# A change to a kernel

A Trainium2 kernel in Tile. Each change is traced through the code before it is run; then its result is given, and at the end why.

## The inputs

From the reference program:

~~~python
D_MODEL = 1024
BATCH = 1
SEQ = 1024
DEPTH = 1
GRID_W = 64
HEAD_DIM = 64
NA_HEADS = 8
NA_KH_MAX = 8
NA_KW = 16
NA_WIDTH = NA_HEADS * HEAD_DIM
SWA_Q_HEADS = 8
SWA_KV_HEADS = 2
SWA_WINDOW = 128
SWA_BLOCK = 128
SWA_Q_WIDTH = SWA_Q_HEADS * HEAD_DIM
SWA_KV_WIDTH = SWA_KV_HEADS * HEAD_DIM
ROPE_THETA = 500000.0
ROPE_DIM = HEAD_DIM // 4
D_FF = 4 * D_MODEL
IN_WIDTH = 3 * NA_WIDTH + SWA_Q_WIDTH + 2 * SWA_KV_WIDTH + 2 * D_MODEL
IN_SPLITS = [
    NA_WIDTH,
    2 * NA_WIDTH,
    3 * NA_WIDTH,
    3 * NA_WIDTH + SWA_Q_WIDTH,
    3 * NA_WIDTH + SWA_Q_WIDTH + SWA_KV_WIDTH,
    3 * NA_WIDTH + SWA_Q_WIDTH + 2 * SWA_KV_WIDTH,
    3 * NA_WIDTH + SWA_Q_WIDTH + 2 * SWA_KV_WIDTH + D_MODEL,
]
DEEPNORM_ALPHA = (2.0 * DEPTH) ** 0.25
DEEPNORM_BETA = (8.0 * DEPTH) ** -0.25
LN_EPS = 1e-5
MASK_VALUE = -1e30
kernel_name = "hybrid_natten_swa_gated_deepnorm_encoder"
_drawn_inputs = setup_inputs
def setup_inputs(seed: int = 0) -> dict:
    key = jax.random.key(seed)
    ks = jax.random.split(key, 24)
    f32 = jnp.float32
    beta = DEEPNORM_BETA
    def nrm(k, shape, scale):
        return jax.random.normal(k, shape, f32) * scale
    col_scale = jnp.concatenate([
        jnp.ones((2 * NA_WIDTH,), f32), jnp.full((NA_WIDTH,), beta, f32),
        jnp.ones((SWA_Q_WIDTH + SWA_KV_WIDTH,), f32), jnp.full((SWA_KV_WIDTH,), beta, f32),
        jnp.ones((2 * D_MODEL,), f32)])
    w_in = nrm(ks[1], (DEPTH, D_MODEL, IN_WIDTH), D_MODEL ** -0.5) * col_scale
    return {
        "x": jax.random.normal(ks[0], (BATCH, SEQ, D_MODEL), f32),
        "ln0_g": 1.0 + nrm(ks[2], (D_MODEL,), 0.05),
        "ln0_b": nrm(ks[3], (D_MODEL,), 0.02),
        "w_in": w_in,
        "b_in": nrm(ks[4], (DEPTH, IN_WIDTH), 0.02),
        "na_rpb": nrm(ks[5], (DEPTH, NA_HEADS, 2 * NA_KH_MAX - 1, 2 * NA_KW - 1), 0.1),
        "swa_sink": nrm(ks[6], (DEPTH, SWA_Q_HEADS), 0.5),
        "w_branch_na": nrm(ks[7], (DEPTH, NA_WIDTH, D_MODEL), NA_WIDTH ** -0.5 * beta),
        "w_branch_swa": nrm(ks[8], (DEPTH, SWA_Q_WIDTH, D_MODEL), SWA_Q_WIDTH ** -0.5 * beta),
        "w_out": nrm(ks[9], (DEPTH, D_MODEL, D_MODEL), D_MODEL ** -0.5 * beta),
        "b_out": nrm(ks[10], (DEPTH, D_MODEL), 0.02),
        "ln1_g": 1.0 + nrm(ks[11], (DEPTH, D_MODEL), 0.05),
        "ln1_b": nrm(ks[12], (DEPTH, D_MODEL), 0.02),
        "w_ff1": nrm(ks[13], (DEPTH, D_MODEL, D_FF), D_MODEL ** -0.5 * beta),
        "b_ff1": nrm(ks[14], (DEPTH, D_FF), 0.02),
        "w_ff2": nrm(ks[15], (DEPTH, D_FF, D_MODEL), D_FF ** -0.5 * beta),
        "b_ff2": nrm(ks[16], (DEPTH, D_MODEL), 0.02),
        "ln2_g": 1.0 + nrm(ks[17], (DEPTH, D_MODEL), 0.05),
        "ln2_b": nrm(ks[18], (DEPTH, D_MODEL), 0.02),
    }
def setup_inputs(seed=0):
    import zlib
    import numpy as np
    out = dict(_drawn_inputs(seed))
    spreads = {}
    factors = {'ln0_b': 2.981,
     'b_in': 8.0,
     'na_rpb': 8.0,
     'swa_sink': 8.0,
     'w_branch_na': 3.9,
     'w_branch_swa': 5.052,
     'w_out': 3.07,
     'b_out': 3.455,
     'ln1_b': 2.88,
     'b_ff1': 6.77,
     'b_ff2': 3.496,
     'ln2_b': 2.908}
    for name, (base, spread) in spreads.items():
        noise = np.random.default_rng([zlib.crc32(name.encode()), seed]).standard_normal(out[name].shape)
        drawn = base * np.exp(spread * noise) if base else spread * noise
        out[name] = __import__('jax').numpy.asarray(drawn.astype(out[name].dtype))
    for name, factor in factors.items():
        out[name] = (out[name] * factor).astype(out[name].dtype)
    return out
~~~

## The kernel

This version passes the check below. Lines that stand in the diff are not repeated here, as marked.

~~~python
import math
from contextlib import ExitStack
import numpy as np
import concourse.bass as bass
import concourse.tile as tile
from concourse import mybir
from concourse._compat import with_exitstack
F32 = mybir.dt.float32
F32R = mybir.dt.float32r
AF = mybir.ActivationFunctionType
ALU = mybir.AluOpType
P = 128
D = 1024
S = 1024
NK = D // P
GW = 64
ROWS = S // GW
NCG = 8
DFF = 4096
ALPHA = 2.0 ** 0.25
EPS = 1e-5
NEG = -1e30
C_QK = 0
C_V = 8
C_QB = 12
C_KB = 16
C_VB = 17
C_G = 18
# ... lines 29 to 35 stand in the diff
                  ident_d, masks_d, rope_d, out):
    nc = tc.nc
    PE, ACT, DVE, POOL = nc.tensor, nc.scalar, nc.vector, nc.gpsimd
    def b32(ap):
        return ap.bitcast(F32)
    cp = ctx.enter_context(tc.tile_pool(name="const", bufs=1))
    r3p = ctx.enter_context(tc.tile_pool(name="r3p", bufs=1))
    r1p = ctx.enter_context(tc.tile_pool(name="r1p", bufs=1))
    wp = ctx.enter_context(tc.tile_pool(name="wp", bufs=3))
    pp = ctx.enter_context(tc.tile_pool(name="pp", bufs=2, space=bass.MemoryType.PSUM))
    dp = ctx.enter_context(tc.tile_pool(name="dp", bufs=1, space=bass.MemoryType.DRAM))
    pstags = ("mm", "s", "t", "o")
    def psum(tag):
        return pp.tile([P, 512], F32, tag=tag, name=f"ps_{tag}")
    ident = cp.tile([P, P], F32, name="ident")
    nc.sync.dma_start(ident, ident_d)
    prm = cp.tile([P, N_PAR], F32, name="prm")
    nc.scalar.dma_start(prm, par)
    snk = cp.tile([P, 2, 8], F32, name="snk")
    nc.scalar.dma_start(snk[:, 0, :], sink.partition_broadcast(P))
    mhalf = cp.tile([P, 1], F32, name="mhalf")
# ... lines 57 to 64 stand in the diff
    def ln_stats(z, pool, tag):
        st = pool.tile([P, 2, 6], F32, tag=tag + "st", name="st", bufs=2)
        mv = pool.tile([P, 4], F32, tag=tag + "mv", name="mv", bufs=3)
        for i in range(2):
            DVE.bn_stats(out=st[:, i, :], in_=z[:, i * 512:(i + 1) * 512])
        DVE.bn_aggr(out=mv[:, 0:2], in_=st)
        DVE.tensor_scalar(out=mv[:, 2:3], in0=mv[:, 1:2], scalar1=EPS, scalar2=None, op0=ALU.add)
        POOL.tensor_tensor(out=mv[:, 3:4], in0=mv[:, 2:3], in1=mhalf, op=ALU.pow)
        return mv
    def load_w(srcs):
        raw = wp.tile([P, 8, P], F32, tag="raw", name="raw", bufs=2)
        for k0, nk, c0, ncol, src in srcs:
            nc.sync.dma_start(raw[:, k0:k0 + nk, c0:c0 + ncol], src.rearrange("(k p) c -> p k c", p=P))
        return split_w(raw)
    def split_w(raw):
        hi = wp.tile([P, 8, P], F32R, tag="whi", name="whi")
        lo = wp.tile([P, 8, P], F32R, tag="wlo", name="wlo")
        ACT.copy(hi, raw)
        DVE.tensor_tensor(out=lo, in0=raw, in1=b32(hi), op=ALU.subtract)
# ... lines 84 to 112 stand in the diff
        return hT[:, part, k, :].rearrange("p (g r c) -> p r g c", g=NCG, c=8)[:, half * 8:(half + 1) * 8]
    def gemm3(ps, w, act, nk=NK, k0=0, first=True, last=True):
        hi, lo = w
        for k in range(nk):
            f, l = first and k == 0, last and k == nk - 1
# ... lines 118 to 129 stand in the diff
            vt = ap.tile([P, 512], F32, tag="vt", name="vt", bufs=1)
            ACT.activation(vt, ps, AF.Identity, bias=bias, scale=1.0)
# ... lines 132 to 143 stand in the diff
                pns = []
                st = ap.tile([P, 8], F32, tag="st", name="st", bufs=4)
                sss = []
                for i in range(2):
                    j = 2 * t + i
                    c0, c1 = max(j - 1, 0), min(j + 2, 8)
                    n = (c1 - c0) * P
# ... lines 151 to 157 stand in the diff
                if sink_h is None:
                    DVE.tensor_scalar(out=st[:, 2:4], in0=st[:, 0:2], scalar1=-0.125, scalar2=None, op0=ALU.mult)
                else:
                    DVE.tensor_scalar(out=st[:, 2:4], in0=st[:, 0:2], scalar1=snk[:, 1, sink_h:sink_h + 1],
# ... lines 162 to 168 stand in the diff
                if sink_h is not None:
                    ACT.activation(st[:, 6:8], st[:, 2:4], AF.Exp, bias=snk[:, 0, sink_h:sink_h + 1], scale=1.0)
                    DVE.tensor_tensor(out=st[:, 4:6], in0=st[:, 4:6], in1=st[:, 6:8], op=ALU.add)
                DVE.reciprocal(out=st[:, 6:8], in_=st[:, 4:6])
                for i in range(2):
                    p, n, c0 = pns[i]
                    DVE.tensor_scalar(out=p[:, :n], in0=p[:, :n], scalar1=st[:, 6 + i:7 + i], scalar2=None,
                                      op0=ALU.mult)
                order = []
                for c in range(max(2 * t - 1, 0), min(2 * t + 3, 8)):
                    for i in range(2):
                        if abs(2 * t + i - c) <= 1:
                            order.append((c, i))
                pth = ap.tile([P, 6, P], F32R, tag="pth", name="pth")
                ptl = ap.tile([P, 6, P], F32R, tag="ptl", name="ptl")
                cut = 3 if order[0][0] == 2 * t - 1 else 2
                for a, b in ((0, cut), (cut, len(order))):
                    pt = psum("t")
                    for u in range(a, b):
                        c, i = order[u]
                        p, n, c0 = pns[i]
                        PE.transpose(pt[:, (u - a) * P:(u - a + 1) * P], p[:, (c - c0) * P:(c - c0 + 1) * P], ident)
                    w = (b - a) * P
                    pv = pt[:, :w].rearrange("p (u f) -> p u f", f=P)
                    ACT.copy(pth[:, a:b, :], pv)
                    DVE.tensor_tensor(out=ptl[:, a:b, :], in0=pv, in1=b32(pth[:, a:b, :]), op=ALU.subtract)
                runs = []
                for u, (c, i) in enumerate(order):
                    if runs and runs[-1][0] == c:
                        runs[-1][2] += 1
                    else:
                        runs.append([c, u, 1, i])
                runs.sort(key=lambda r: -r[2])
# ... lines 202 to 213 stand in the diff
        return v
    def na_qk(h):
        w = load_w([(0, 8, 0, 64, w_in[:, h * 64:(h + 1) * 64]),
                    (0, 8, 64, 64, w_in[:, 512 + h * 64:512 + (h + 1) * 64])])
        q = ap.tile([P, S], F32R, tag="q", name="q", bufs=3)
        kh = ap.tile([P, S], F32R, tag="kh", name="kh")
        kl = ap.tile([P, S], F32R, tag="kl", name="kl")
        bq, bk = prm[0:64, C_QK + h:C_QK + h + 1], prm[64:P, C_QK + h:C_QK + h + 1]
        for half in range(2):
            cs = slice(half * 512, (half + 1) * 512)
            ps = psum("mm")
            gemm3(ps, w, lambda part, k: h_perm(part, k, half))
            ACT.activation(q[0:64, cs], ps[0:64, :], AF.Identity, bias=bq, scale=1.0)
            ACT.activation(kh[64:P, cs], ps[64:P, :], AF.Identity, bias=bk, scale=1.0)
            ACT.activation(kh[0:64, cs], ps[64:P, :], AF.Identity, bias=bk, scale=1.0)
            DVE.scalar_tensor_tensor(out=q[64:P, cs], in0=ps[0:64, :], scalar=bq, in1=b32(q[0:64, cs]),
                                     op0=ALU.add, op1=ALU.subtract)
            DVE.scalar_tensor_tensor(out=kl[64:P, cs], in0=ps[64:P, :], scalar=bk, in1=b32(kh[64:P, cs]),
# ... lines 232 to 239 stand in the diff
            nc.sync.dma_start(tb[r * 8:(r + 1) * 8].rearrange("p a g c -> p a (g c)"),
                                e_d[h, :, 15 - r:31 - r, :])
        POOL.tensor_scalar(out=tb, in0=tb, scalar1=8.0, scalar2=None, op0=ALU.mult)
        bm = ap.tile([P, 896], F32, tag="x1", name="bm", bufs=1)
        for o, g0, n, m in ((0, 0, 3, mk[:, 0:384]), (384, 1, 2, mk[:, 384:640]), (640, 0, 2, mk[:, 384:640])):
            for g in range(n):
                POOL.tensor_tensor(
                    out=bm[:, o + g * P:o + (g + 1) * P].rearrange("p (a c) -> p a c", c=8),
                    in0=tb[:, :, g0 + g, :],
                    in1=m[:, g * P:(g + 1) * P].rearrange("p (a c) -> p a c", c=8), op=ALU.add)
# ... lines 250 to 261 stand in the diff
            qk = na_qk(h + 1)
    def rope(ps, bias, half):
        qf = ap.tile([P, 512], F32, tag="x2", name="qf", bufs=1)
        qs = ap.tile([P, 512], F32, tag="vt", name="qs", bufs=1)
        cs = ap.tile([P, 2, 512], F32, tag="x1", name="cs", bufs=1)
        nc.scalar.dma_start(cs, rope_d[:, half])
        ACT.activation(qf, ps, AF.Identity, bias=bias, scale=1.0)
        DVE.stream_shuffle(qs, qf, SWAP)
        POOL.tensor_tensor(out=qf, in0=qf, in1=cs[:, 0, :], op=ALU.mult)
        DVE.tensor_tensor(out=qs, in0=qs, in1=cs[:, 1, :], op=ALU.mult)
        DVE.tensor_tensor(out=qf, in0=qf, in1=qs, op=ALU.add)
        return qf
    def swa_k():
        w = load_w([(0, 8, 0, P, w_in[:, 2048:2176])])
        khs = [ap.tile([P, S], F32R, tag="kh", name="kh") for _ in range(2)]
        kls = [ap.tile([P, S], F32R, tag="kl", name="kl") for _ in range(2)]
        for half in range(2):
            cs = slice(half * 512, (half + 1) * 512)
            ps = psum("mm")
            gemm3(ps, w, lambda part, k: h_nat(part, k, half))
            kf = rope(ps, prm[:, C_KB:C_KB + 1], half)
            for i in range(2):
                a, b = slice(i * 64, i * 64 + 64), slice(64 - i * 64, 128 - i * 64)
                DVE.tensor_copy(khs[i][a, cs], kf[a])
                DVE.tensor_copy(khs[i][b, cs], kf[a])
                DVE.tensor_tensor(out=kls[i][a, cs], in0=kf[a], in1=b32(khs[i][a, cs]), op=ALU.subtract)
                DVE.tensor_copy(kls[i][b, cs], b32(kls[i][a, cs]))
        return khs, kls
    def swa_q(hp):
        w = load_w([(0, 8, 0, P, w_in[:, 1536 + hp * P:1536 + (hp + 1) * P])])
        qs = [ap.tile([P, S], F32R, tag="q", name="q", bufs=3) for _ in range(2)]
        for half in range(2):
            cs = slice(half * 512, (half + 1) * 512)
            ps = psum("mm")
            gemm3(ps, w, lambda part, k: h_nat(part, k, half))
            qf = rope(ps, prm[:, C_QB + hp:C_QB + hp + 1], half)
            for i in range(2):
                a, b = slice(i * 64, i * 64 + 64), slice(64 - i * 64, 128 - i * 64)
                DVE.tensor_copy(qs[i][a, cs], qf[a])
# ... lines 301 to 320 stand in the diff
    mctx = ExitStack()
    mp = mctx.enter_context(tc.tile_pool(name="mp", bufs=2))
    for c in range(8):
        ACT.copy(oS[:, 0, c, :], oT[:, c, :])
        DVE.tensor_tensor(out=oS[:, 1, c, :], in0=oT[:, c, :], in1=b32(oS[:, 0, c, :]), op=ALU.subtract)
    mx = r3p.tile([P, 8, S], F32, tag="r3", name="mx")
    def o_na(part, k, half):
        return oS[:, part, k, half * 512:(half + 1) * 512]
    def o_swa(part, k, half):
# ... lines 330 to 346 stand in the diff
            DVE.tensor_tensor(out=sg[half], in0=pa, in1=sg[half], op=ALU.mult)
            pb = psum("o")
            gemm3(pb, wb, lambda part, k: o_swa(part, k, half), nk=4, k0=4)
            DVE.tensor_tensor(out=sg[2 + half], in0=pb, in1=sg[2 + half], op=ALU.mult)
            POOL.tensor_tensor(out=mx[:, f, half * 512:(half + 1) * 512], in0=sg[half], in1=sg[2 + half], op=ALU.add)
    mctx.close()
    wo = r1p.tile([P, 2, NK, D], F32R, tag="r1", name="wo")
    for k in range(NK):
        raw = wp.tile([P, D], F32, tag="raw", name="raw", bufs=2)
        nc.sync.dma_start(raw, w_out[k * P:(k + 1) * P, :])
        ACT.copy(wo[:, 0, k, :], raw)
# ... lines 358 to 402 stand in the diff
    acc = r3p.tile([P, NCG, D], F32, tag="r3", name="acc")
    fw = r1p.tile([P, 16, D], F32R, tag="r1", name="fw")
    ra = fp.tile([P, D], F32, name="ra")
    rb = fp.tile([P, D], F32, name="rb")
    rc = fp.tile([P, D], F32, name="rc")
    nfc = DFF // P
    def h1(part, k, half):
        return h1T[:, part, k, half * 512:(half + 1) * 512]
    def ff1(c):
        raw = wp.tile([P, 8, P], F32, tag="raw", name="raw", bufs=2)
        nc.sync.dma_start(raw, w_ff1[:, c * P:(c + 1) * P].rearrange("(k p) c -> p k c", p=P))
        s0 = 2 * (c % 4)
        hi = fw[:, s0, :].rearrange("p (k c) -> p k c", k=8)
# ... lines 416 to 423 stand in the diff
            gemm3(ps, (hi, lo), lambda part, k: h1(part, k, half))
            u = fp.tile([P, 512], F32, tag="u", name="u", bufs=1)
            ACT.activation(u, ps, AF.Relu, bias=prm[:, C_F1 + c:C_F1 + c + 1], scale=1.0)
            DVE.tensor_tensor(out=u, in0=u, in1=u, op=ALU.mult)
            ACT.copy(uh[:, cs], u)
            DVE.tensor_tensor(out=ul[:, cs], in0=u, in1=b32(uh[:, cs]), op=ALU.subtract)
        return uh, ul
    def ff2w(c):
        raw = wp.tile([P, D], F32, tag="raw", name="raw", bufs=2)
        nc.sync.dma_start(raw, w_ff2[c * P:(c + 1) * P, :])
        s0 = 8 + 2 * (c % 4)
        ACT.copy(fw[:, s0, :], raw)
        DVE.tensor_tensor(out=fw[:, s0 + 1, :], in0=raw, in1=b32(fw[:, s0, :]), op=ALU.subtract)
# ... lines 437 to 487 stand in the diff
    rs = np.clip(r - 4, 0, 8)
    row_ok = (r[None, :] >= rs[:, None]) & (r[None, :] < rs[:, None] + 8)
    inner = []
    for g in range(3):
        d = 8 * (g - 1) + c[None, :] - c[:, None]
        inner.append(row_ok & (d >= -8) & (d <= 7))
    edge = [row_ok, row_ok]
    band = []
    i = np.arange(128)
    for g in range(3):
        d = 128 * (g - 1) + i[None, :] - i[:, None]
        band.append(np.abs(d) <= 128)
    ok = np.concatenate(inner + edge + band, axis=1)
    return np.where(ok, np.float32(0.0), np.float32(NEG)).astype(np.float32)
def _rope():
    rd = 16
    f = np.float32
    inv = np.power(f(500000.0), (-np.arange(0, rd, 2, dtype=f) / f(rd)).astype(f)).astype(f)
    ang = (np.arange(S, dtype=f)[:, None] * inv[None, :]).astype(f)
    cos, sin = np.cos(ang).astype(f), np.sin(ang).astype(f)
    t = np.zeros((128, 2, S), f)
    t[:, 0, :] = 1.0
    for h in (0, 64):
        for d in range(8):
            t[h + d, 0] = cos[:, d]
            t[h + 8 + d, 0] = cos[:, d]
            t[h + d, 1] = -sin[:, d]
            t[h + 8 + d, 1] = sin[:, d]
    return np.ascontiguousarray(t.reshape(128, 2, 2, 512).transpose(0, 2, 1, 3))
def kernel(**inputs):
    import concourse.bacc as _bacc
    from concourse.bass_utils import run_bass_kernel_spmd as _run
    a = {k: np.ascontiguousarray(np.asarray(v)) for k, v in inputs.items()}
    b_in = a["b_in"][0]
    qk = np.concatenate([b_in[0:512].reshape(8, 64).T, b_in[512:1024].reshape(8, 64).T], axis=0)
    par = np.concatenate([
        qk,
        b_in[1024:1536].reshape(4, 128).T,
        b_in[1536:2048].reshape(4, 128).T,
        b_in[2048:2176].reshape(1, 128).T,
        b_in[2176:2304].reshape(1, 128).T,
        b_in[2304:4352].reshape(16, 128).T,
# ... lines 530 to 535 stand in the diff
    rpbp = np.pad(a["na_rpb"][0], ((0, 0), (8, 8), (0, 0)))
    arrays = {
        "x": a["x"][0].reshape(ROWS, NCG, 8, D).transpose(1, 0, 2, 3).reshape(S, D), "w_in": a["w_in"][0], "w_na": a["w_branch_na"][0], "w_swa": a["w_branch_swa"][0],
        "w_out": a["w_out"][0], "w_ff1": a["w_ff1"][0], "w_ff2": a["w_ff2"][0],
        "par": par, "rows": rows, "rpbp": rpbp, "sink": a["swa_sink"][0],
        "ident": np.eye(128, dtype=np.float32), "masks": _masks(), "rope": _rope(),
    }
    arrays = {f"in_{k}": np.ascontiguousarray(v) for k, v in arrays.items()}
    nc = _bacc.Bacc("TRN2", target_bir_lowering=False, num_devices=1)
    args = [nc.dram_tensor(n, v.shape, mybir.dt.from_np(v.dtype), kind="ExternalInput").ap()
            for n, v in arrays.items()]
    o = nc.dram_tensor("out_0", (S, D), F32, kind="ExternalOutput").ap()
    with tile.TileContext(nc) as tc:
        encoder_block(tc, *args, o)
    r = _run(nc, [arrays], core_ids=[0])
    y = r.results[0]["out_0"].reshape(NCG, ROWS, 8, D).transpose(1, 0, 2, 3)
    return np.ascontiguousarray(y).reshape(1, S, D)
~~~

## The check

Each version is built for the chip and then run in the instruction-level simulator with its race detector on. The run must end, and the outputs must be finite and agree with the reference within bounds. A version can fail by a data race, a semaphore race, a deadlock, NaN or inf, wrong values, a read of memory that it has not written, or a refusal by the build. The simulator fills memory that was never written with NaN and refuses most reads of bytes that still belong to an earlier tile. Tile gives a tile its slot at its first write; tiles of one tag take their slots in the order in which the code first writes them, while other ready work may be reordered; a deadlock over slots is found when the kernel is built. The race detector takes semaphore waits and drains, with what follows from them, as order. Queue order serves between TensorE's matmuls and transposes, except in the row-tile case below; on another engine it does not order a compute instruction's write after an earlier compute instruction's read, whatever the distance. It also counts as data races, when nothing orders them, two engines on one PSUM bank and 32-partition quadrant, reads included; two matmuls from different row tiles of one tiling mode into one bank and quadrant; and two Pool instructions in which different Q7 cores both read or both write the same 16 partitions, the cores being counted from each operand's start partition. A wait on an engine's compute instruction covers its earlier compute instructions. Most reads of SBUF or PSUM bytes last written under another tensor's name are refused, padding included.

## Change 1, to the kernel above

~~~diff
--- before.py
+++ after.py
@@ -29,7 +29,10 @@
 C_F1 = 34
 C_G1 = 66
 C_B1 = 74
-N_PAR = 82
+C_G0 = 82
+C_B0 = 90
+N_PAR = 98
+N_AHEAD = 2
 SWAP = [(i + 8) % 16 if i < 16 else i for i in range(32)]
 @with_exitstack
 def encoder_block(ctx, tc, x, w_in, w_na, w_swa, w_out, w_ff1, w_ff2, par, rows, rpbp, sink,
@@ -57,8 +60,9 @@
     POOL.memset(mhalf, -0.5)
     def row_bc(i):
         return rows[i].partition_broadcast(P)
-    h0_d = dp.tile([NCG, P, D], F32, name="h0_d")
-    xn_d = dp.tile([NCG, P, D], F32, name="xn_d")
+    xn0_d = dp.tile([NCG, P, D], F32, name="xn0_d")
+    xn1_d = dp.tile([NCG, P, D], F32, name="xn1_d")
+    sg_d = dp.tile([N_AHEAD, 2, 2, P, 512], F32, name="sg_d")
     e_d = dp.tile([8, 8, 31, 24], F32, name="e_d")
     xv = x.rearrange("(g t) d -> g t d", g=NCG)
     ov = out.rearrange("(g t) d -> g t d", g=NCG)
@@ -84,29 +88,26 @@
         return hi, lo
     hT = r1p.tile([P, 2, NK, S], F32R, tag="r1", name="hT")
     ln = r3p.tile([P, 8, D], F32, tag="r3", name="ln")
-    for i in range(2):
-        nc.scalar.dma_start(ln[:, i, :], row_bc(i))
-    for g in range(NCG):
-        z = ln[:, 2 + g % 6, :]
-        nc.sync.dma_start(z, xv[g])
-        mv = ln_stats(z, cp, "l0")
+    actx = ExitStack()
+    ap = actx.enter_context(tc.tile_pool(name="ap", bufs=2))
+    def normalise(z, mv):
         DVE.tensor_scalar(out=mv[:, 2:3], in0=mv[:, 0:1], scalar1=mv[:, 3:4], scalar2=-1.0,
                           op0=ALU.mult, op1=ALU.mult)
         ACT.activation(z, z, AF.Identity, bias=mv[:, 2:3], scale=mv[:, 3:4])
-        DVE.tensor_tensor(out=z, in0=z, in1=ln[:, 0, :], op=ALU.mult)
-        POOL.tensor_tensor(out=z, in0=z, in1=ln[:, 1, :], op=ALU.add)
-        for q in range(2):
+    def ln0_half(half):
+        for g in range(half * 4, half * 4 + 4):
+            nc.sync.dma_start(ln[:, g, :], xv[g])
+            normalise(ln[:, g, :], ln_stats(ln[:, g, :], cp, "l0"))
+        cs = slice(half * 512, (half + 1) * 512)
+        for k in range(NK):
             ps = psum("t")
-            for k in range(4):
-                PE.transpose(ps[:, k * P:(k + 1) * P], z[:, (q * 4 + k) * P:(q * 4 + k + 1) * P], ident)
-            pv = ps.rearrange("p (k t) -> p k t", k=4)
-            hh = hT[:, 0, q * 4:q * 4 + 4, g * P:(g + 1) * P]
-            ACT.copy(hh, pv)
-            DVE.tensor_tensor(out=hT[:, 1, q * 4:q * 4 + 4, g * P:(g + 1) * P], in0=pv, in1=b32(hh),
-                              op=ALU.subtract)
-        nc.scalar.dma_start(h0_d[g], z)
-    for c in range(8):
-        nc.sync.dma_start(e_d[:, c, :, :], rpbp[:, :, 7 - c:31 - c])
+            for g in range(4):
+                PE.transpose(ps[:, g * P:(g + 1) * P], ln[:, half * 4 + g, k * P:(k + 1) * P], ident)
+            t = ap.tile([P, 512], F32, tag=("vt", "x2")[k % 2], name="t", bufs=1)
+            ACT.activation(t, ps, AF.Identity, bias=prm[:, C_B0 + k:C_B0 + k + 1], scale=prm[:, C_G0 + k:C_G0 + k + 1])
+            DVE.tensor_copy(hT[:, 0, k, cs], t)
+            (POOL if k % 2 else DVE).tensor_tensor(out=hT[:, 1, k, cs], in0=t, in1=b32(hT[:, 0, k, cs]),
+                                                   op=ALU.subtract)
     def h_perm(part, k, half):
         return hT[:, part, k, half * 512:(half + 1) * 512]
     def h_nat(part, k, half):
@@ -118,12 +119,8 @@
             PE.matmul(ps, hi[:, k0 + k, :], act(0, k), start=f, stop=False)
             PE.matmul(ps, hi[:, k0 + k, :], act(1, k), start=False, stop=False)
             PE.matmul(ps, lo[:, k0 + k, :], act(0, k), start=False, stop=l)
-    oT = r3p.tile([P, 8, S], F32, tag="r3", name="oT")
-    actx = ExitStack()
-    ap = actx.enter_context(tc.tile_pool(name="ap", bufs=2))
     def project_v(w, bias, hsel):
-        vh = ap.tile([P, 8, P], F32R, tag="vh", name="vh")
-        vl = ap.tile([P, 8, P], F32R, tag="vl", name="vl")
+        vv = ap.tile([P, 8, 2, 2, 64], F32R, tag="vv", name="vv")
         for half in range(2):
             ps = psum("mm")
             gemm3(ps, w, lambda part, k: hsel(part, k, half))
@@ -132,12 +129,12 @@
             pt = psum("t")
             for i in range(4):
                 PE.transpose(pt[:, i * P:(i + 1) * P], vt[:, i * P:(i + 1) * P], ident)
-            pv = pt.rearrange("p (g f) -> p g f", g=4)
-            hh = vh[:, half * 4:half * 4 + 4, :]
+            pv = pt.rearrange("p (g h f) -> p g h f", g=4, h=2)
+            hh = vv[:, half * 4:half * 4 + 4, :, 0, :]
             ACT.copy(hh, pv)
-            DVE.tensor_tensor(out=vl[:, half * 4:half * 4 + 4, :], in0=pv, in1=b32(hh), op=ALU.subtract)
-        return vh, vl
-    def attend(q, kh, kl, vh, vl, vc, bias_of, sink_h, o_chunk, o_row):
+            DVE.tensor_tensor(out=vv[:, half * 4:half * 4 + 4, :, 1, :], in0=pv, in1=b32(hh), op=ALU.subtract)
+        return vv
+    def attend(q, kh, kl, vv, vi, bias_of, sink_h, o_chunk, o_row):
         for hf in range(2):
             po = psum("o")
             for t in (2 * hf, 2 * hf + 1):
@@ -151,7 +148,7 @@
                     ps = psum("s")
                     PE.matmul(ps[:, :n], q[:, j * P:(j + 1) * P], kh[:, c0 * P:c1 * P], start=True, stop=False)
                     PE.matmul(ps[:, :n], q[:, j * P:(j + 1) * P], kl[:, c0 * P:c1 * P], start=False, stop=True)
-                    ss = ap.tile([P, 384], F32, tag="ss", name="ss", bufs=3)
+                    ss = ap.tile([P, 384], F32, tag="ss", name="ss", bufs=6)
                     DVE.tensor_tensor_reduce(out=ss[:, :n], in0=ps[:, :n], in1=bias_of(j), scale=1.0, scalar=NEG,
                                              op0=ALU.add, op1=ALU.max, accum_out=st[:, i:i + 1])
                     sss.append((ss, n, c0))
@@ -162,7 +159,7 @@
                                       scalar2=-0.125, op0=ALU.max, op1=ALU.mult)
                 for i in range(2):
                     ss, n, c0 = sss[i]
-                    p = ap.tile([P, 384], F32, tag="p", name="p", bufs=4)
+                    p = ss
                     ACT.activation(p[:, :n], ss[:, :n], AF.Exp, bias=st[:, 2 + i:3 + i], scale=0.125,
                                    accum_out=st[:, 4 + i:5 + i])
                     pns.append((p, n, c0))
@@ -202,12 +199,16 @@
                 cols = (t - 2 * hf) * 256
                 nmm = 0
                 for c, u, w, i in runs:
-                    dst = po[0:64, cols + i * P:cols + (i + w) * P]
-                    for a, b in ((vh, pth), (vl, pth), (vh, ptl)):
-                        PE.matmul(dst, a[:, c, vc:vc + 64], b[:, u:u + w, :].rearrange("p u f -> p (u f)"),
-                                  start=(nmm == 0), stop=(nmm == 3 * len(runs) - 1))
-                        nmm += 1
-            ACT.copy(oT[o_row:o_row + 64, o_chunk, hf * 512:(hf + 1) * 512], po[0:64, :])
+                    cc = slice(cols + i * P, cols + (i + w) * P)
+                    vs = vv[:, c, vi, :, :].rearrange("p a f -> p (a f)")
+                    PE.matmul(po[:, cc], vs, pth[:, u:u + w, :].rearrange("p u f -> p (u f)"),
+                              start=(nmm == 0), stop=False)
+                    nmm += 1
+                    PE.matmul(po[0:64, cc], vs[:, 0:64], ptl[:, u:u + w, :].rearrange("p u f -> p (u f)"),
+                              start=False, stop=(nmm == len(runs)))
+            oo = oT[o_row:o_row + 64, o_chunk, hf * 512:(hf + 1) * 512]
+            ACT.copy(oo, po[64:P, :])
+            DVE.tensor_tensor(out=oo, in0=po[0:64, :], in1=oo, op=ALU.add)
     def na_inputs(hp):
         wv = load_w([(0, 8, 0, P, w_in[:, 1024 + hp * P:1024 + (hp + 1) * P])])
         v = project_v(wv, prm[:, C_V + hp:C_V + hp + 1], h_perm)
@@ -232,8 +233,8 @@
                                      op0=ALU.add, op1=ALU.subtract)
             DVE.tensor_copy(kl[0:64, cs], b32(kl[64:P, cs]))
         return q, kh, kl
-    mk = ap.tile([P, 1024], F32, tag="mk", name="mk", bufs=1)
-    nc.scalar.dma_start(mk, masks_d)
+    mk = ap.tile([P, 640], F32, tag="mk", name="mk", bufs=1)
+    nc.scalar.dma_start(mk, masks_d[:, 0:640])
     def na_bias(h):
         tb = ap.tile([P, 16, 3, 8], F32, tag="x2", name="tb", bufs=1)
         for r in range(16):
@@ -250,12 +251,18 @@
         def bias_of(j):
             return bm[:, 384:640] if j == 0 else bm[:, 640:896] if j == 7 else bm[:, 0:384]
         return bias_of
+    ln0_half(0)
     v = na_inputs(0)
+    ln0_half(1)
     qk = na_qk(0)
+    for g in range(NCG):
+        nc.scalar.dma_start(xn0_d[g], ln[:, g, :])
+    for c in range(8):
+        nc.sync.dma_start(e_d[:, c, :, :], rpbp[:, :, 7 - c:31 - c])
+    oT = r3p.tile([P, 8, S], F32, tag="r3", name="oT")
     for h in range(8):
-        vh, vl = v
         bias_of = na_bias(h)
-        attend(*qk, vh, vl, (h % 2) * 64, bias_of, None, h // 2, (h % 2) * 64)
+        attend(*qk, v, h % 2, bias_of, None, h // 2, (h % 2) * 64)
         if h % 2 == 1 and h < 7:
             v = na_inputs(h // 2 + 1)
         if h < 7:
@@ -301,20 +308,33 @@
                 DVE.tensor_tensor(out=qs[i][b, cs], in0=qf[a], in1=b32(qs[i][a, cs]), op=ALU.subtract)
         return qs
     DVE.tensor_scalar(out=snk[:, 1, :], in0=snk[:, 0, :], scalar1=8.0, scalar2=None, op0=ALU.mult)
+    bd = ap.tile([P, 384], F32, tag="mk", name="bd", bufs=1)
+    nc.scalar.dma_start(bd, masks_d[:, 640:1024])
     def band(j):
-        return mk[:, 768:1024] if j == 0 else mk[:, 640:896] if j == 7 else mk[:, 640:1024]
+        return bd[:, 128:384] if j == 0 else bd[:, 0:256] if j == 7 else bd
     khs, kls = swa_k()
     wv = load_w([(0, 8, 0, P, w_in[:, 2176:2304])])
-    vh, vl = project_v(wv, prm[:, C_VB:C_VB + 1], h_nat)
+    vv = project_v(wv, prm[:, C_VB:C_VB + 1], h_nat)
     qs = swa_q(0)
     for hp in range(4):
         cur = qs
         for i in range(2):
             h = 2 * hp + i
             kv = h // 4
-            attend(cur[i], khs[kv], kls[kv], vh, vl, kv * 64, band, h, 4 + hp, i * 64)
+            attend(cur[i], khs[kv], kls[kv], vv, kv, band, h, 4 + hp, i * 64)
         if hp < 3:
             qs = swa_q(hp + 1)
+    def load_gate(gi, f):
+        return load_w([(0, 8, 0, P, w_in[:, 2304 + gi * D + f * P:2304 + gi * D + (f + 1) * P])])
+    for f in range(N_AHEAD):
+        for gi in range(2):
+            w = load_gate(gi, f)
+            for half in range(2):
+                ps = psum("mm")
+                gemm3(ps, w, lambda part, k: h_perm(part, k, half))
+                s_ = ap.tile([P, 512], F32, tag="sg", name="sa", bufs=1)
+                ACT.activation(s_, ps, AF.Identity, bias=prm[:, C_G + gi * 8 + f:C_G + gi * 8 + f + 1], scale=1.0)
+                nc.sync.dma_start(sg_d[f, gi, half], s_)
     actx.close()
     r2p = ctx.enter_context(tc.tile_pool(name="r2p", bufs=1))
     oS = r2p.tile([P, 2, 8, S], F32R, tag="r2", name="oS")
@@ -330,17 +350,20 @@
         return oS[:, part, 4 + k, :].rearrange("p (r g c) -> p g r c", g=NCG, c=8)[:, half * 4:half * 4 + 4]
     for f in range(8):
         fs = slice(f * P, (f + 1) * P)
-        wga = load_w([(0, 8, 0, P, w_in[:, 2304 + f * P:2304 + (f + 1) * P])])
-        wgb = load_w([(0, 8, 0, P, w_in[:, 3328 + f * P:3328 + (f + 1) * P])])
         wb = load_w([(0, 4, 0, P, w_na[:, fs]), (4, 4, 0, P, w_swa[:, fs])])
         sg = []
-        for gi, w in enumerate((wga, wgb)):
+        for gi in range(2):
+            w = load_gate(gi, f) if f >= N_AHEAD else None
             for half in range(2):
+                s_ = mp.tile([P, 512], F32, tag=f"sg{gi}", name="sg")
+                sg.append(s_)
+                if w is None:
+                    nc.sync.dma_start(s_, sg_d[f, gi, half])
+                    ACT.activation(s_, s_, AF.Sigmoid)
+                    continue
                 ps = psum(pstags[gi])
                 gemm3(ps, w, lambda part, k: h_perm(part, k, half))
-                s_ = mp.tile([P, 512], F32, tag=f"sg{gi}", name="sg")
                 ACT.activation(s_, ps, AF.Sigmoid, bias=prm[:, C_G + gi * 8 + f:C_G + gi * 8 + f + 1], scale=1.0)
-                sg.append(s_)
         for half in range(2):
             pa = psum("t")
             gemm3(pa, wb, lambda part, k: o_na(part, k, half), nk=4)
@@ -358,45 +381,53 @@
         DVE.tensor_tensor(out=wo[:, 1, k, :], in0=raw, in1=b32(wo[:, 0, k, :]), op=ALU.subtract)
     h1T = r2p.tile([P, 2, NK, S], F32R, tag="r2", name="h1T")
     octx = ExitStack()
-    op_ = octx.enter_context(tc.tile_pool(name="op", bufs=2))
-    bo = op_.tile([P, D], F32, name="bo", bufs=1)
-    nc.scalar.dma_start(bo, row_bc(2))
-    for g in range(NCG):
-        z = op_.tile([P, D], F32, tag="z", name="z")
-        nc.sync.dma_start(z, h0_d[g])
-        mh = wp.tile([P, 8, P], F32R, tag="whi", name="mh")
-        ml = wp.tile([P, 8, P], F32R, tag="wlo", name="ml")
-        src = mx[:, :, g * P:(g + 1) * P]
-        ACT.copy(mh, src)
-        DVE.tensor_tensor(out=ml, in0=src, in1=b32(mh), op=ALU.subtract)
-        for n in range(2):
-            ps = psum(pstags[2 * (g % 2) + n])
-            ns = slice(n * 512, (n + 1) * 512)
-            for k in range(NK):
-                PE.matmul(ps, mh[:, k, :], wo[:, 0, k, ns], start=(k == 0), stop=False)
-                PE.matmul(ps, mh[:, k, :], wo[:, 1, k, ns], start=False, stop=False)
-                PE.matmul(ps, ml[:, k, :], wo[:, 0, k, ns], start=False, stop=(k == NK - 1))
-            DVE.scalar_tensor_tensor(out=z[:, ns], in0=z[:, ns], scalar=ALPHA, in1=ps, op0=ALU.mult, op1=ALU.add)
-            POOL.tensor_tensor(out=z[:, ns], in0=z[:, ns], in1=bo[:, ns], op=ALU.add)
-        mv = ln_stats(z, cp, "l0")
-        DVE.tensor_scalar(out=z, in0=z, scalar1=mv[:, 0:1], scalar2=mv[:, 3:4],
-                          op0=ALU.subtract, op1=ALU.mult)
-        nc.scalar.dma_start(xn_d[g], z)
-        for q in range(2):
-            ps = psum(pstags[2 * (g % 2) + q])
-            ht = op_.tile([P, 4, P], F32, tag="ht", name="ht", bufs=1)
-            for k in range(4):
-                kk = q * 4 + k
-                PE.transpose(ps[:, k * P:(k + 1) * P], z[:, kk * P:(kk + 1) * P], ident)
-            for k in range(4):
-                kk = q * 4 + k
-                DVE.tensor_scalar(out=ht[:, k, :], in0=ps[:, k * P:(k + 1) * P],
-                                  scalar1=prm[:, C_G1 + kk:C_G1 + kk + 1], scalar2=prm[:, C_B1 + kk:C_B1 + kk + 1],
-                                  op0=ALU.mult, op1=ALU.add)
-            hh = h1T[:, 0, q * 4:q * 4 + 4, g * P:(g + 1) * P]
-            ACT.copy(hh, ht)
-            DVE.tensor_tensor(out=h1T[:, 1, q * 4:q * 4 + 4, g * P:(g + 1) * P], in0=ht, in1=b32(hh),
-                              op=ALU.subtract)
+    op_ = octx.enter_context(tc.tile_pool(name="op", bufs=3))
+    r0 = wp.tile([P, D], F32, tag="raw", name="r0", bufs=2)
+    nc.scalar.dma_start(r0, row_bc(0))
+    r1 = wp.tile([P, D], F32, tag="raw", name="r1", bufs=2)
+    nc.scalar.dma_start(r1, row_bc(1))
+    r2 = op_.tile([P, D], F32, tag="z", name="r2")
+    nc.scalar.dma_start(r2, row_bc(2))
+    DVE.tensor_scalar(out=r0, in0=r0, scalar1=ALPHA, scalar2=None, op0=ALU.mult)
+    DVE.scalar_tensor_tensor(out=r1, in0=r1, scalar=ALPHA, in1=r2, op0=ALU.mult, op1=ALU.add)
+    for gp in range(4):
+        zs = []
+        for g in (2 * gp, 2 * gp + 1):
+            z = op_.tile([P, D], F32, tag="z", name="z")
+            zs.append(z)
+            nc.sync.dma_start(z, xn0_d[g])
+            POOL.tensor_tensor(out=z, in0=z, in1=r0, op=ALU.mult)
+            POOL.tensor_tensor(out=z, in0=z, in1=r1, op=ALU.add)
+            mh = wp.tile([P, 8, P], F32R, tag="whi", name="mh")
+            ml = wp.tile([P, 8, P], F32R, tag="wlo", name="ml")
+            src = mx[:, :, g * P:(g + 1) * P]
+            ACT.copy(mh, src)
+            DVE.tensor_tensor(out=ml, in0=src, in1=b32(mh), op=ALU.subtract)
+            for n in range(2):
+                ps = psum(pstags[n])
+                ns = slice(n * 512, (n + 1) * 512)
+                for k in range(NK):
+                    PE.matmul(ps, mh[:, k, :], wo[:, 0, k, ns], start=(k == 0), stop=False)
+                    PE.matmul(ps, mh[:, k, :], wo[:, 1, k, ns], start=False, stop=False)
+                    PE.matmul(ps, ml[:, k, :], wo[:, 0, k, ns], start=False, stop=(k == NK - 1))
+                DVE.tensor_tensor(out=z[:, ns], in0=ps, in1=z[:, ns], op=ALU.add)
+            normalise(z, ln_stats(z, cp, "l0"))
+            nc.scalar.dma_start(xn1_d[g], z)
+        ts_ = slice(gp * 256, (gp + 1) * 256)
+        for q in range(4):
+            ps = psum(("t", "o")[q % 2])
+            for k in range(2):
+                for i in range(2):
+                    kk = 2 * q + k
+                    PE.transpose(ps[:, (2 * k + i) * P:(2 * k + i + 1) * P], zs[i][:, kk * P:(kk + 1) * P], ident)
+            t = op_.tile([P, 2, 256], F32, tag="t", name="t", bufs=1)
+            for k in range(2):
+                kk = 2 * q + k
+                ACT.activation(t[:, k, :], ps[:, k * 256:(k + 1) * 256], AF.Identity,
+                               bias=prm[:, C_B1 + kk:C_B1 + kk + 1], scale=prm[:, C_G1 + kk:C_G1 + kk + 1])
+            hh = h1T[:, 0, 2 * q:2 * q + 2, ts_]
+            DVE.tensor_copy(hh, t)
+            DVE.tensor_tensor(out=h1T[:, 1, 2 * q:2 * q + 2, ts_], in0=t, in1=b32(hh), op=ALU.subtract)
     octx.close()
     fctx = ctx
     fp = fctx.enter_context(tc.tile_pool(name="fp", bufs=1))
@@ -416,8 +447,12 @@
         lo = fw[:, s0 + 1, :].rearrange("p (k c) -> p k c", k=8)
         ACT.copy(hi, raw)
         DVE.tensor_tensor(out=lo, in0=raw, in1=b32(hi), op=ALU.subtract)
-        uh = wp.tile([P, S], F32R, tag="whi", name="uh")
-        ul = wp.tile([P, S], F32R, tag="wlo", name="ul")
+        if c < nfc - 2:
+            uh = wp.tile([P, S], F32R, tag="whi", name="uh")
+            ul = wp.tile([P, S], F32R, tag="wlo", name="ul")
+        else:
+            s1 = 4 * (c - nfc + 2) // 2
+            uh, ul = fw[:, s1, :], fw[:, s1 + 1, :]
         for half in range(2):
             cs = slice(half * 512, (half + 1) * 512)
             ps = psum("mm")
@@ -437,51 +472,53 @@
         return fw[:, s0, :], fw[:, s0 + 1, :]
     for i, t in enumerate((ra, rb, rc)):
         nc.scalar.dma_start(t, row_bc(3 + i))
-    POOL.tensor_scalar(out=ra, in0=ra, scalar1=ALPHA, scalar2=None, op0=ALU.mult)
-    POOL.tensor_scalar(out=rb, in0=rb, scalar1=ALPHA, scalar2=None, op0=ALU.mult)
-    POOL.tensor_tensor(out=rb, in0=rb, in1=rc, op=ALU.add)
+    DVE.tensor_scalar(out=ra, in0=ra, scalar1=ALPHA, scalar2=None, op0=ALU.mult)
+    DVE.scalar_tensor_tensor(out=rb, in0=rb, scalar=ALPHA, in1=rc, op0=ALU.mult, op1=ALU.add)
     def acc_init(g):
-        nc.scalar.dma_start(acc[:, g, :], xn_d[g])
-        POOL.tensor_tensor(out=acc[:, g, :], in0=acc[:, g, :], in1=ra, op=ALU.mult)
+        nc.scalar.dma_start(acc[:, g, :], xn1_d[g])
+        DVE.tensor_tensor(out=acc[:, g, :], in0=acc[:, g, :], in1=ra, op=ALU.mult)
         POOL.tensor_tensor(out=acc[:, g, :], in0=acc[:, g, :], in1=rb, op=ALU.add)
     def finish(g):
         z = acc[:, g, :]
         mv = ln_stats(z, cp, "l0")
         DVE.tensor_scalar(out=mv[:, 2:3], in0=mv[:, 0:1], scalar1=mv[:, 3:4], scalar2=-1.0,
                           op0=ALU.mult, op1=ALU.mult)
-        ACT.activation(z, z, AF.Identity, bias=mv[:, 2:3], scale=mv[:, 3:4])
-        DVE.tensor_tensor(out=z, in0=z, in1=ra, op=ALU.mult)
-        POOL.tensor_tensor(out=z, in0=z, in1=rb, op=ALU.add)
-        nc.sync.dma_start(ov[g], z)
-    us = {0: ff1(0), 1: ff1(1)}
-    for g in range(NCG):
-        acc_init(g)
-    nb = nfc // 2
-    cnt = 0
-    for b in range(nb):
-        ws = [ff2w(2 * b), ff2w(2 * b + 1)]
-        if 2 * b + 2 < nfc:
-            us[2 * b + 2] = ff1(2 * b + 2)
-        if b == nb - 1:
-            for i, t in enumerate((ra, rb)):
-                nc.scalar.dma_start(t, row_bc(6 + i))
+        for n in range(2):
+            zn = z[:, n * 512:(n + 1) * 512]
+            rn = slice(n * 512, (n + 1) * 512)
+            ACT.activation(zn, zn, AF.Identity, bias=mv[:, 2:3], scale=mv[:, 3:4])
+            DVE.tensor_tensor(out=zn, in0=zn, in1=ra[:, rn], op=ALU.mult)
+            (DVE if g == NCG - 1 and n == 0 else POOL).tensor_tensor(out=zn, in0=zn, in1=rb[:, rn], op=ALU.add)
+            nc.sync.dma_start(ov[g][:, rn], zn)
+    def ff2(cs, ws, last):
         for g in range(NCG):
             gs = slice(g * P, (g + 1) * P)
             for n in range(2):
                 ns = slice(n * 512, (n + 1) * 512)
-                ps = psum(("s", "t", "o")[cnt % 3])
-                cnt += 1
-                for i in range(2):
-                    uh, ul = us[2 * b + i]
+                ps = psum(("s", "t", "o")[(2 * g + n) % 3])
+                for i, c in enumerate(cs):
+                    uh, ul = us[c]
                     wh, wl = ws[i]
                     PE.matmul(ps, uh[:, gs], wh[:, ns], start=(i == 0), stop=False)
                     PE.matmul(ps, uh[:, gs], wl[:, ns], start=False, stop=False)
-                    PE.matmul(ps, ul[:, gs], wh[:, ns], start=False, stop=(i == 1))
+                    PE.matmul(ps, ul[:, gs], wh[:, ns], start=False, stop=(i == len(cs) - 1))
                 DVE.tensor_tensor(out=acc[:, g, ns], in0=ps, in1=acc[:, g, ns], op=ALU.add)
-            if b == nb - 1:
+            if last:
                 finish(g)
-        if 2 * b + 3 < nfc:
-            us[2 * b + 3] = ff1(2 * b + 3)
+    us = {0: ff1(0), 1: ff1(1)}
+    for g in range(NCG):
+        acc_init(g)
+    for c in range(0, nfc - 4, 2):
+        ws = [ff2w(c), ff2w(c + 1)]
+        us[c + 2] = ff1(c + 2)
+        ff2((c, c + 1), ws, False)
+        us[c + 3] = ff1(c + 3)
+    c = nfc - 4
+    us[c + 2], us[c + 3] = ff1(c + 2), ff1(c + 3)
+    ws = [ff2w(c + i) for i in range(4)]
+    for i, t in enumerate((ra, rb)):
+        nc.scalar.dma_start(t, row_bc(6 + i))
+    ff2(range(c, c + 4), ws, True)
 def _masks():
     r = np.arange(128) // 8
     c = np.arange(128) % 8
@@ -530,6 +567,8 @@
         a["b_ff1"][0].reshape(32, 128).T,
         a["ln1_g"][0].reshape(8, 128).T,
         a["ln1_b"][0].reshape(8, 128).T,
+        a["ln0_g"].reshape(8, 128).T,
+        a["ln0_b"].reshape(8, 128).T,
     ], axis=1)
     rows = np.stack([a["ln0_g"], a["ln0_b"], a["b_out"][0], a["ln1_g"][0], a["ln1_b"][0], a["b_ff2"][0],
                      a["ln2_g"][0], a["ln2_b"][0]])
~~~

### Trace

1. The diff, hunk by hunk.
- Constants: `C_G0 = 82`, `C_B0 = 90`, `N_PAR = 98`, `N_AHEAD = 2`.
- DRAM tiles: `h0_d`/`xn_d` become `xn0_d`/`xn1_d`, and `sg_d` is added.
- First LayerNorm: `ln0_half(half)` normalises four groups into `ln`, transposes into tag "t", and writes `hT[:, 0/1, k, cs]`. Pool `ap` opens earlier.
- `project_v`: `vh`, `vl` become one `vv` [P, 8, 2, 2, 64].
- `attend`: `ss` gets 6 buffers, `p = ss`, the V product uses 128 stationary columns, and two PSUM halves are added at the end.
- Masks: `mk` has 640 columns, and `bd` takes tag "mk" later.
- Start order: `ln0_half(0)`, `na_inputs(0)`, `ln0_half(1)`, `na_qk(0)`, then the stores of `xn0_d`, the `e_d` copies, and `oT`.
- Gates: for f = 0, 1 they are computed early into `sg_d` and read back in the mixing loop.
- Output projection: pairs of groups, `z` with 3 buffers, `r0`, `r1`, `r2`.
- Feed-forward: the last two `uh`, `ul` live in `fw`, the last step takes four chunks, and `finish` works in halves.
- Host: two blocks are added to `par`.

2. Parameters. The blocks end at 82 with `C_B1` = 74..81. The two added blocks of 8 fill 82..89 and 90..97, so the width is 98 = `N_PAR`. In `ln0_half`, `bias=prm[:, C_B0 + k...]` and `scale=prm[:, C_G0 + k...]` are per-partition after the transpose, where the partition is feature k*128+p. That matches `reshape(8, 128).T`. Closed.

3. Writes of `hT`. In `ln0_half(0)`, g = 0..3 and `cs = slice(0, 512)`. For k = 0, 1, ..., 7 the lines `DVE.tensor_copy(hT[:, 0, k, cs], t)` and the subtract into `hT[:, 1, k, cs]` write columns 0..511 of both parts. `ln0_half(1)` has g = 4..7 and `cs = slice(512, 1024)`. The transposes of `ln[:, half * 4 + g, ...]` take groups just normalised. The Pool form at odd k reads `t` and `hT`, both SBUF, which is legal. The function is right for its own half. Columns 512..1023 are written by `ln0_half(1)` alone.

4. Reads of `hT` before that. Does `na_inputs(0)`, placed between the two calls, need only the first half? It runs `v = project_v(wv, prm[...], h_perm)`. Inside stands `for half in range(2):` with `gemm3(ps, w, lambda part, k: hsel(part, k, half))`. `h_perm` returns `hT[:, part, k, half * 512:(half + 1) * 512]`.
- Trip half = 0: k = 0..7 read columns 0..511, written by step 3. Good.
- Trip half = 1, k = 0: `PE.matmul(ps, hi[:, k0 + k, :], act(0, k), ...)` reads `hT[:, 0, 0, 512:1024]`. The next matmul reads `hT[:, 1, 0, 512:1024]`. The same holds to k = 7.
At this point in the code the only writer so far is `ln0_half(0)`. The call is eager Python; nothing printed defers the second trip, and `return vv` comes after both.

5. Could scheduling rescue it? Dependencies follow the order in which the code issues accesses. The read comes first, so the later write in `ln0_half(1)` becomes a write after a read and is held until the matmuls are done. No schedule may put the write first. The bytes belong to tile `hT`, the first tile of tag "r1", which got its slot at its first write. No printed line writes the upper columns earlier, so the moving operand is never-written memory, which the simulator fills with NaN. The failure does not depend on timing.

6. What follows from it. The second trip's `ps` would go through `vt`, the transposes and `vv[:, 4:8]`, hence into heads 0 and 1. The first fault is the read itself. The other places are checked briefly below.

7. `attend`. The stationary operand is `vv[:, c, vi]`, 2×64 contiguous columns: high part in 0..63, low part in 64..127. The first matmul gives vh·pth in partitions 0..63 and vl·pth in 64..127; the second adds vh·ptl to 0..63. `start` is set only at `nmm == 0`, on all four quadrants. As the Trainium skill's PSUM page states, it clears bits over the bank without touching data, so the other t's finished columns survive. Later runs overwrite where bits are clear and add where they are set. With R runs, `nmm` reaches R before the last low matmul, so `stop` falls there. The upper half gets no `stop`; the PSUM page says that flag has no observable effect on hardware. After `ACT.copy(oo, po[64:P, :])`, a DVE add with one PSUM input is legal.

8. Space at the tight points, per partition. `ap`: vt 2048, x2 2048, x1 4096, vv 16384, st 128, ss 9216, pth 6144, ptl 6144, q 12288, kh 8192, kl 8192, mk 2560, sg 2048 = 79488. With r3 32768, r1 65536, wp 32768 and about 1248 of constants the total is 211808, under about 212,800. The `op` stage: z 12288 and t 2048 give 14336; with r2 65536 the total is 212192. Both fit.

9. Slot of tag "r3". `ln` is last read by the `xn0_d` stores, and `oT` is first written after that in `attend`. `mx` and `acc` follow in turn. No cycle appears.

10. Early gates. `sg_d[f, gi, half]` is written for f = 0, 1 and read at the same indices when `f < N_AHEAD`; the bias is already added before `AF.Sigmoid`. Closed.

11. Output projection. `r0` = α·g, `r1` = α·b + b_out, with `r2` as one of three "z" slots, released after use. A pair holds two slots. `xn0_d` holds the normalised input, since `normalise` works in place. The transposes fill (2k+i)*128, matching `ps[:, k * 256:(k + 1) * 256]` over two groups. Closed.

12. Feed-forward. Weights of c = 30, 31 sit in `fw` slots 4..7. `s1` is 0 for c = 30 and 2 for c = 31, so their activations take slots 0..3, last used as weights of chunks 28 and 29. `ff2w(28..31)` takes slots 8..15. The main loop covers c = 0..26 and makes `us` up to 29. No overlap of live slots.

13. Weighing. Steps 8 to 12 leave no comparable fault. Step 4 is met near the start on every schedule: the V projection's second half multiplies columns 512..1023 of `hT` before `ln0_half(1)` writes them. NaN would be the visible sign, but its origin is a read of unwritten memory. The forecast is that failure.

Verdict before the run: it reads memory that it has not written, or goes out of bounds (chance of passing: 3 in 100).

### Result

The version read memory that it had not written, or went out of bounds.

~~~text
RuntimeError: Attempt to read data for sbuf tensor hT_84 (id: 10) accessed memory that's uninitialized
~~~

## Why change 1 failed

Another version passed the same check. Against the failing version (the hunks that bear on the fault; 5 others are left out):

~~~diff
--- before.py
+++ after.py
@@ -252,8 +255,8 @@
             return bm[:, 384:640] if j == 0 else bm[:, 640:896] if j == 7 else bm[:, 0:384]
         return bias_of
     ln0_half(0)
+    ln0_half(1)
     v = na_inputs(0)
-    ln0_half(1)
     qk = na_qk(0)
     for g in range(NCG):
         nc.scalar.dma_start(xn0_d[g], ln[:, g, :])
~~~

The cause is the order `ln0_half(0)`, `v = na_inputs(0)`, `ln0_half(1)`. The first call writes `hT[:, 0, k, cs]` and `hT[:, 1, k, cs]` with `cs` = 0..511 only. `na_inputs(0)` calls `project_v`, whose `for half in range(2):` runs both trips. At half = 1, `h_perm` gives `hT[:, part, k, half * 512:(half + 1) * 512]`, so the matmuls read columns 512..1023. Their only writer, `ln0_half(1)`, is issued later, and it can only follow those reads as a write after a read. The message names `hT_84` as uninitialized. It does not name the reading instruction; likely that is the first matmul of half = 1, the moving operand `act(0, k)` at k = 0.

The deciding rule is the check's refusal of never-written bytes, confirmed by the message. The order of calls comes from the code.

The repair issues `ln0_half(1)` before `v = na_inputs(0)`. Both halves are then written before any read, which cures the fault. A chip would be harmed too: by the code, the second half of the V projection for heads 0 and 1 would multiply whatever bytes lay in SBUF and give wrong values (not run).

The trace in hindsight. The forecast was right. Step 4 decided it by running both trips of `project_v` against the one half written in step 3, and step 5 showed that no schedule could put the write first. No step that carries the forecast is false; the remark in step 13 that NaN would be the visible sign missed, since the run stopped with the message about uninitialized memory. The sums recount to 79488, 211808 and 212192 bytes, all under about 212,800. The slots in step 12 recount too: `s1` is 0 and 2, the weights of 30 and 31 start at slots 4 and 6. The failing run stopped at `hT`, so by itself it leaves the values of steps 7 and 10 to 12 unsettled.

To carry over. When a producer is split into halves and a consumer is moved between the two calls, run the consumer's own loop over halves and check that every column it reads has been written by the calls before it.
